# A change to a kernel

A Trainium2 kernel in raw Bass. Each change is traced through the code before it is run; then its result is given, and at the end why.

## The inputs

From the reference program:

~~~python
D_MODEL = 1024
BATCH = 1
SEQ = 256
DEPTH = 2
CHUNK = 64
MEM_LEN = 256
EPS = 1e-6
ROPE_THETA = 10000.0
MIX_WIDTH = D_MODEL // 2
A_HEAD_DIM = 64
A_HEADS = MIX_WIDTH // A_HEAD_DIM
A_KV_HEADS = A_HEADS // 4
A_WINDOW = 128
A_WIN_CHUNKS = A_WINDOW // CHUNK
B_BLOCK = 128
B_GROUPS = 4
B_GROUP_DIM = MIX_WIDTH // B_GROUPS
C_GROUPS = 8
C_CONV = 3
N_BRANCH = 3
X_HEADS = 4
X_HEAD_DIM = D_MODEL // X_HEADS
N_GROUPS = 4
EXPERTS_PER_GROUP = 8
N_EXPERTS = N_GROUPS * EXPERTS_PER_GROUP
TOP_K = 2
EXPERT_FF = D_MODEL // 2
MOE_BLOCK = 128
IN_WIDTHS = (A_HEADS * A_HEAD_DIM, A_KV_HEADS * A_HEAD_DIM, A_KV_HEADS * A_HEAD_DIM,
             MIX_WIDTH, MIX_WIDTH, MIX_WIDTH, MIX_WIDTH, MIX_WIDTH, N_BRANCH * D_MODEL)
IN_TOTAL = (A_HEADS + 2 * A_KV_HEADS) * A_HEAD_DIM + 5 * MIX_WIDTH + N_BRANCH * D_MODEL
kernel_name = 'hybrid_chunk_causal_swa_gmlp_shortconv_hmoe'
_drawn_inputs = setup_inputs
def setup_inputs(seed: int = 0) -> dict:
    key = jax.random.key(seed)
    ks = jax.random.split(key, 27)
    L, D = DEPTH, D_MODEL
    def nrm(k, shape, scale):
        return jax.random.normal(k, shape, jnp.float32) * scale
    return {
        'x': nrm(ks[0], (BATCH, SEQ, D), 1.0),
        'mem': nrm(ks[1], (BATCH, MEM_LEN, D), 1.0),
        'positions': jnp.broadcast_to(jnp.arange(SEQ, dtype=jnp.int32), (BATCH, SEQ)),
        'mix_norm': 1.0 + nrm(ks[2], (L, D), 0.05),
        'w_in': nrm(ks[3], (L, D, IN_TOTAL), D ** -0.5),
        'b_gate': nrm(ks[4], (L, N_BRANCH * D), 0.1),
        'attn_sinks': nrm(ks[5], (L, A_HEADS), 0.5),
        'gmlp_ln_g': 1.0 + nrm(ks[6], (L, MIX_WIDTH), 0.05),
        'gmlp_ln_b': nrm(ks[7], (L, MIX_WIDTH), 0.02),
        'gmlp_w_s': nrm(ks[8], (L, B_GROUPS, B_BLOCK, B_BLOCK), B_BLOCK ** -0.5),
        'gmlp_b_s': 1.0 + nrm(ks[9], (L, B_GROUPS, B_BLOCK), 0.1),
        'conv_w': nrm(ks[10], (L, C_CONV, MIX_WIDTH), C_CONV ** -0.5),
        'w_branch': nrm(ks[11], (L, N_BRANCH, MIX_WIDTH, D), MIX_WIDTH ** -0.5),
        'w_out': nrm(ks[12], (L, D, D), D ** -0.5),
        'xattn_norm': 1.0 + nrm(ks[13], (L, D), 0.05),
        'mem_norm': 1.0 + nrm(ks[14], (L, D), 0.05),
        'w_xq': nrm(ks[15], (L, D, D), D ** -0.5),
        'w_xkv': nrm(ks[16], (L, D, 2 * D), D ** -0.5),
        'w_xo': nrm(ks[17], (L, D, D), D ** -0.5),
        'ffn_norm': 1.0 + nrm(ks[18], (L, D), 0.05),
        'w_router_group': nrm(ks[19], (L, D, N_GROUPS), D ** -0.5),
        'b_router_group': nrm(ks[20], (L, N_GROUPS), 0.01),
        'w_router_expert': nrm(ks[21], (L, D, N_EXPERTS), D ** -0.5),
        'b_router_expert': nrm(ks[22], (L, N_EXPERTS), 0.01),
        'w_expert_in': nrm(ks[23], (L, N_EXPERTS, D, 2 * EXPERT_FF), D ** -0.5),
        'w_expert_out': nrm(ks[24], (L, N_EXPERTS, EXPERT_FF, D), EXPERT_FF ** -0.5),
        'final_norm': 1.0 + nrm(ks[25], (D,), 0.05),
    }
def setup_inputs(seed=0):
    import zlib
    import numpy as np
    out = dict(_drawn_inputs(seed))
    spreads = {}
    factors = {'attn_sinks': 8.0,
     'xattn_norm': 3.108,
     'mem_norm': 3.115,
     'b_router_expert': 2.929,
     'b_router_group': 3.493}
    for name, (base, spread) in spreads.items():
        noise = np.random.default_rng([zlib.crc32(name.encode()), seed]).standard_normal(out[name].shape)
        drawn = base * np.exp(spread * noise) if base else spread * noise
        out[name] = __import__('jax').numpy.asarray(drawn.astype(out[name].dtype))
    for name, factor in factors.items():
        out[name] = (out[name] * factor).astype(out[name].dtype)
    return out
~~~

## The kernel

This version passes the check below. Parts that the changes do not touch are left out, as marked.

~~~python
from contextlib import ExitStack
import numpy as np
import concourse.bass as bass
from concourse import mybir
F32 = mybir.dt.float32
F32R = mybir.dt.float32r
I32 = mybir.dt.int32
ALU = mybir.AluOpType
ACT = mybir.ActivationFunctionType
AX = mybir.AxisListType
P = 128
D = 1024
T = 256
L = 2
KC = D // P
TB = T // P
MW = 512
# ... lines 18 to 24 left out
NEG = -1e30
R = 6
UNIT = 4096
# ... lines 28 to 35 stand in the diff
             + [f"{n}{i}{h}" for h in range(2) for i in range(3) for n in ("gate", "br")]
             + ["wo0", "wo1", "xq0", "xq1", "xo0", "xo1"])
def plan_units():
    number, first_expert, pieces, at = {}, [], [], 0
    for layer in range(L):
        names = [(layer, n) for n in (KV_UNITS if layer == 0 else []) + MIX_UNITS]
        for key in names:
            number[key] = at
            at += 1
            pieces += [key + (h,) for h in range(1 if key[1] == "kv" else 2)]
        pieces += [(layer + 1, n, h) for n in KV_UNITS if layer + 1 < L for h in range(2)]
        first_expert.append(at)
# ... lines 48 to 62 left out
def plan_jobs():
    def jobs(layer, table):
        return [(layer, row[0], i + (row[2] if len(row) > 2 else 0)) for row in table for i in range(row[1])]
    order = jobs(0, [("first", 1), ("mem", 4), ("xk", 2), ("vec", 2), ("memnorm", 1), ("x", 4), ("xk", 1, 2), ("norm0", 1), ("xk", 1, 3), ("xv", 4)])
    for layer in range(L):
# ... lines 68 to 74 stand in the diff
        early = key[0] > 0 and key[1] in ("xk", "xv")
        bank = 6 if early else bank_of.get(key[1], at % 8)
# ... lines 77 to 80 left out
        elif key[1] == "norm0":
# ... lines 82 to 86 left out
        at = bank + 1
    ended = []
    for n, key in enumerate(order):
        if key[1] == "norm0" and key[0] > 0:
# ... lines 91 to 96 stand in the diff
JOB = plan_jobs()
def jobs_before(layer, name, bank):
    keys = list(JOB)
    return sum(JOB[key][0] == bank for key in keys[:keys.index((layer, name, 0))])
def piece_job(layer, unit, half):
    if unit == "kv":
        return JOB[layer, "v", 0]
    if unit[:2] in ("xk", "xv", "wo", "xq", "xo"):
        return JOB[layer, unit[:2], 2 * int(unit[2]) + half]
    return JOB[layer, unit, half]
def trunk(nc, A, out):
    with ExitStack() as ctx:
        def sb(name, shape, dt=F32):
            return ctx.enter_context(nc.sbuf_tensor(name, shape, dt))
        def sem(name):
            return ctx.enter_context(nc.semaphore(name))
        def placed(name, shape, dt=F32):
            at = -(-nc.sbuf_base // 32) * 32
            return sb(name, shape, dt), at
        ring, ring_at = placed("ring", [P, R, UNIT])
        xT = sb("xT", [P, KC, T])
        AW = 10640
        h_hi, hhi_at = placed("h_hi", [P, KC, T], F32R)
        w_hi, whi_at = placed("w_hi", [P, HI, UNIT // 2], F32R)
        hT, hT_at = placed("hT", [P, KC, T])
        assert hT_at == whi_at + 4 * HI * (UNIT // 2)
        spare_unit, spare_at = placed("spare_unit", [P, UNIT])
        arena, arena_at = placed("arena", [P, AW])
        psum = ctx.enter_context(nc.psum_tensor("banks", [P, 8, 512], F32))
# ... lines 126 to 134 left out
        small = sb("small", [P, 96])
# ... lines 136 to 145 left out
        lnt = sb("lnt", [P, 2, MW])
# ... lines 147 to 151 left out
        ident = cst[:, C_ID:C_ID + P]
# ... lines 153 to 166 left out
        def region(at, *shape):
            n = int(np.prod(shape))
            assert at + n <= AW, (at, n)
            return shaped(arena[:, at:at + n], shape)
# ... lines 171 to 222 left out
        vx = region(6528, TB, D)
# ... lines 224 to 232 left out
        tab = region(9562, 64)
        sg = region(9626, P)
# ... lines 235 to 240 stand in the diff
        spare_loaded = [sem(f"spare_loaded{i}") for i in range(4)]
        def expert_place(layer, n):
# ... lines 243 to 250 left out
        S = {n: sem(n) for n in (
            "acc_ready", "units_used", "act_step", "dve_step", "pool_step", "x_loaded", "mem_loaded", "cst_loaded", "small_loaded", "mn_loaded", "rows_loaded", "first_loaded", "ident_loaded", "first_high", "first_split",
# ... lines 253 to 265 left out
        extra_sems = [dict(moe_sems(f"extra{i}"), loaded=sem(f"extra_loaded{i}"), used=sem(f"extra_used{i}")) for i in range(L)]
# ... lines 267 to 282 left out
        def job_begin(pe, layer, name, i=0):
            bank, _, before = JOB[layer, name, i]
            if before:
                pe.wait_ge(bank_free[bank], before)
            return psum[:, bank, :]
        def job_wait(eng, layer, name, i=0):
            bank, ready, _ = JOB[layer, name, i]
            eng.wait_ge(S["acc_ready"], ready)
            return psum[:, bank, :]
        def free(layer, name, i=0):
# ... lines 293 to 295 left out
        def _(sp):
# ... lines 297 to 331 left out
            sp.dma_start(mem_raw, A["mem"][0].rearrange("(t p) d -> p t d", p=P)).then_inc(S["mem_loaded"], 16)
            first = ring[:, 0, 0:KC * 512].rearrange("p (k n) -> p k n", k=KC)
            sp.dma_start(first[:, 0:4, :], source(0, "xk0")[:, 0:4, :]).then_inc(S["first_loaded"], 16)
            sp.dma_start(first[:, 4:8, :], source(0, "xk0")[:, 4:8, :]).then_inc(slot_loaded[0], 16)
# ... lines 336 to 343 stand in the diff
            for name in KV_UNITS[2:]:
                load_dense(0, name)
            def router_loads(layer):
                sp.dma_start(wr[:, :, 0:NG], A["w_router_group"][layer].rearrange("(k p) n -> p k n", p=P)).then_inc(S["wr_loaded"], 16)
                sp.dma_start(wr[:, :, NG:], A["w_router_expert"][layer].rearrange("(k p) n -> p k n", p=P)).then_inc(S["wr_loaded"], 16)
            def gating_loads(layer):
                sp.dma_start(wsr[:, :, :], A["gmlp_w_s"][layer].rearrange("g i j -> i g j")).then_inc(S["ws_loaded"], 16)
                sp.dma_start(lnt[:, 0, :], A["gmlp_ln_g"][layer:layer + 1].broadcast_to([P, MW])).then_inc(S["ln_loaded"], 16)
                sp.dma_start(lnt[:, 1, :], A["gmlp_ln_b"][layer:layer + 1].broadcast_to([P, MW])).then_inc(S["ln_loaded"], 16)
                sp.dma_start(bs[0:1, :], A["gmlp_b_s"][layer].rearrange("g i -> (g i)").unsqueeze(0)).then_inc(S["ln_loaded"], 16)
            for layer in range(L):
                for name in MIX_UNITS[3:] if layer else MIX_UNITS:
                    if name == "u":
                        sp.dma_start(sinks[:, :, :], A["attn_sinks"].unsqueeze(0).broadcast_to([P, L, 8])).then_inc(S["small_loaded"], 16)
                        sp.dma_start(rbias[:, :, 0:NG], A["b_router_group"].unsqueeze(0).broadcast_to([P, L, NG])).then_inc(S["small_loaded"], 16)
                        sp.dma_start(rbias[:, :, NG:], A["b_router_expert"].unsqueeze(0).broadcast_to([P, L, NE])).then_inc(S["small_loaded"], 16)
                        for l in range(L):
                            sp.dma_start(gff[:, l, :].rearrange("p (h k) -> p h k", h=2),
                                         A["ffn_norm"][l].rearrange("(h p k) -> p h k", h=2, p=P)).then_inc(S["gff_loaded"], 16)
                        router_loads(0)
                    if name == "vg":
                        if layer:
                            sp.wait_ge(S["stage_stored0"], 64)
                            sp.wait_ge(S["stage_stored1"], 64)
                            sp.wait_ge(S["acc_ready"], JOB[layer - 1, "moe", 3][1])
                            router_loads(layer)
                        else:
                            sp.wait_ge(S["acc_ready"], JOB[0, "x", 3][1])
                            sp.wait_ge(S["rooted"], 2)
                            sp.wait_ge(S["k_made"], 4)
# ... lines 374 to 379 stand in the diff
                            sp.wait_ge(S["acc_ready"], piece_job(layer, KV_UNITS[-1], 1)[1])
                        sp.dma_start(spare_units[0], w1[R // 3, R % 3]).then_inc(spare_loaded[0], 16)
                u0 = FIRST_EXPERT[layer]
                w1 = A["w_expert_in"][layer].rearrange("e (h p k) n -> e h p (k n)", h=2, p=P)
                w2 = A["w_expert_out"][layer].rearrange("e (p k) n -> e p (k n)", p=P)
# ... lines 385 to 394 left out
                for n in range(R):
# ... lines 396 to 399 left out
                    if n == R - 1 and SPARE[layer] > 1:
                        sp.wait_ge(S["acc_ready"], piece_job(layer, "xo1", 1)[1])
                        spare_load(1)
                        sp.wait_ge(S["ssq_ready"], 4 * (layer + 1))
# ... lines 404 to 428 left out
                X = extra_sems[layer]
# ... lines 430 to 432 left out
                sp.sem_inc(X["used"], 1)
                sp.wait_ge(S["table_ready"], layer + 1)
                count = sp.value_load(tabi[0:1, 32:33], min_val=0, max_val=XB)
                with sp.If(count > 0):
                    with sp.Fori(0, count) as k:
                        e = sp.value_load(tabi[0:1, bass.ds(k, 1)], min_val=0, max_val=NE - 1)
                        sp.wait_ge(X["used"], k + 1)
                        for x in range(3):
                            expert_unit(ring[:, (u1 + x) % R, :], e, x, X["loaded"])
                for name in MIX_UNITS[:3] if layer + 1 < L else []:
                    load_dense(layer + 1, name)
# ... lines 444 to 453 stand in the diff
            pool.memset(ones[:, :], 1.0).then_inc(S["pool_step"], 1)
        @block.scalar
        def _(act):
            steps = [0]
            def link(ins):
                steps[0] += 1
                ins.then_inc(S["act_step"], 1)
                act.wait_ge(S["act_step"], steps[0])
            def post(ins, stage):
                link(ins)
                act.sem_inc(S[stage], 1)
# ... lines 465 to 485 left out
            act.dma_start(cst[:, 0:P], A["cst"][:, 0:P]).then_inc(S["ident_loaded"], 16)
            rows = A["mem_norm"].rearrange("l (r p) -> r l p", p=P)
            act.dma_start(vecrows[ROW_MN:ROW_MN + KC, :, :], rows).then_inc(S["mn_loaded"], 16)
            act.dma_start(cst[:, P:], A["cst"][:, P:]).then_inc(S["cst_loaded"], 16)
            two = lambda acc: acc.rearrange("p (c t) -> p c t", c=2)
            def evac(layer, name, i, dst, signal, func=None, view=two):
                src = view(job_wait(act, layer, name, i))
                post(act.copy(dst, src) if func is None else act.activation(dst, src, func), signal)
                act.sem_inc(free(layer, name, i), 1)
            def root(no, layer, name):
                acc = job_wait(act, layer, name)
                post(act.activation(std, acc[:, 0:T], ACT.Sqrt, bias=small[:, 95:96], scale=1.0 / D), "std_ready")
                act.sem_inc(free(layer, name), 1)
            n_norm, n_full, n_x = [0], [0], [0]
            def token_roots(layer):
                for j in range(4):
                    acc = job_wait(act, layer, "htok", j)
                    post(act.activation(hT[:, 2 * (j % 2):2 * (j % 2) + 2, :], two(acc), ACT.Square, accum_out=ssq[:, j:j + 1]), "ssq_ready")
                act.wait_ge(S["ssq_biased"], layer + 1)
                for tb in range(TB):
                    post(act.activation(rms_tok[:, tb:tb + 1], ssq[:, 2 + tb:3 + tb], ACT.Sqrt, bias=ssq_bias[:, tb:tb + 1],
                                        scale=1.0 / D), "rms_ready")
# ... lines 508 to 516 left out
            def x_high():
                for i in range(4):
                    act.wait_ge(S["h_full"], 4 * n_full[0] + i + 1)
                    post(act.copy(h_hi[:, 2 * i:2 * i + 2, :], hT[:, 2 * i:2 * i + 2, :]), "h_high")
                n_full[0] += 1
            def x_norm(layer, name, split_high):
                x_squares()
                x_root(layer, name)
                if split_high:
                    x_high()
            def memory_high(layer, memory, high, chunks=range(KC)):
                for k in chunks:
                    post(act.activation(high[:, k, :], memory(k), ACT.Copy,
                                        scale=vec[:, layer, ROW_MN + k:ROW_MN + k + 1]), "m_high")
            def v_part(i):
                acc = two(job_wait(act, 0, "xv", i))
                for tb in range(TB):
                    post(act.activation(v_made[:, tb, i * 256:i * 256 + 256], acc[:, tb, :], ACT.Copy,
                                        scale=mem_rstd_tok[:, tb:tb + 1]), "kv_made")
                act.sem_inc(free(0, "xv", i), 1)
            def token_squares(raw, sums, roots):
                for tb in range(TB):
                    link(act.activation(hT[:, 0:4, :].rearrange("p a b -> p (a b)"), raw[:, tb, :], ACT.Square,
                                        accum_out=sums[:, tb:tb + 1]))
# ... lines 541 to 570 left out
            act.sem_inc(free(0, "norm0"), 1)
# ... lines 572 to 590 left out
            for layer in range(L):
# ... lines 592 to 640 left out
                for h in range(2):
                    for i in range(3):
                        for j in range(2):
# ... lines 644 to 647 left out
                            for c in range(2):
                                col = ROW_GATE + i * KC + h * 4 + j * 2 + c
                                link(act.activation(sig[:, j, c * T:(c + 1) * T], acc[:, c * T:(c + 1) * T], ACT.Sigmoid,
                                                    bias=vec[:, layer, col:col + 1]))
# ... lines 652 to 684 left out
                for tb in range(TB):
                    post(act.activation(xrms[:, tb:tb + 1], xsq[:, 2 + tb:3 + tb], ACT.Sqrt, bias=xsq_bias[:, tb:tb + 1],
                                        scale=1.0 / D), "xrms_ready")
# ... lines 688 to 711 left out
                for i in range(4):
# ... lines 713 to 715 left out
                    acc = job_wait(act, layer, "xpv", i)
# ... lines 717 to 721 left out
                act.wait_ge(S["rstd_ready"], layer + 1)
                for j in range(4):
                    half, tb = j // 2, j % 2
                    acc = job_wait(act, layer, "htok", j)
# ... lines 726 to 733 left out
                def next_kv(n):
# ... lines 735 to 740 left out
                    if n in KV_PIECE_IN:
# ... lines 742 to 744 left out
                        stored = S[f"stage_stored{i % 2}"]
                        if kind or i >= 2:
                            act.wait_ge(stored, 16 * (2 * kind + i // 2))
                        evac(layer + 1, ("xk", "xv")[kind], i, two(stage), "kv_made")
                        if kind == 0:
                            act.dma_start(kv_dram[layer + 1, 0][:, i * 512:(i + 1) * 512], stage).then_inc(stored, 16)
                        else:
                            act.dma_start(kv_dram[layer + 1, 1].rearrange("p (t d) -> p t d", t=TB)[:, :, i * 256:(i + 1) * 256],
                                          two(stage)).then_inc(stored, 16)
                act.wait_ge(S["gff_loaded"], 32)
                def experts(Q, turn, ne, after=lambda e: None, banks=GATHER):
                    n0 = turn * ne
                    for k in range(KC):
                        act.wait_ge(Q["gathered"], turn * 4 + (k // 2 + 1))
                        act.activation(xTe[:, k, 0:ne * SL], psum[:, banks[k // 2], k % 2 * T:k % 2 * T + ne * SL], ACT.Copy,
                                       scale=gff[:, layer, k:k + 1]).then_inc(Q["xe_ready"], 1)
                    for e in range(ne):
                        act.wait_ge(Q["gu_ready"], n0 + (e + 1))
                        act.activation(sg, psum[:, 4, (e % 2) * T:(e % 2) * T + P], ACT.Silu).then_inc(Q["silu_ready"], 1)
                        act.wait_ge(Q["swt_turned"], n0 + (e + 1))
                        act.copy(swt, psum[:, 7, 0:T]).then_inc(Q["swt_ready"], 1)
                        after(e)
                base = layer * TURNS
                if layer + 1 < L:
                    for turn in range(TURNS):
                        experts(main_sems, base + turn, EI, lambda e: next_kv(turn * EI + e), GATHER if turn else FIRST_GATHER)
                else:
                    experts(main_sems, base, EI, banks=FIRST_GATHER)
                    with act.Fori(base + 1, base + TURNS) as turn:
                        experts(main_sems, turn, EI)
                act.wait_ge(S["table_ready"], layer + 1)
                count = act.value_load(tabi[0:1, 32:33], min_val=0, max_val=XB)
# ... lines 777 to 785 stand in the diff
            def link(ins):
                steps[0] += 1
                ins.then_inc(S["dve_step"], 1)
                dve.wait_ge(S["dve_step"], steps[0])
            def post(ins, stage):
                link(ins)
                dve.sem_inc(S[stage], 1)
            split = [0]
            def split_to(layer, unit, half, ahead=2):
                while split[0] <= ahead_of(layer, unit, half, ahead):
# ... lines 796 to 802 left out
            two = lambda acc: acc.rearrange("p (c t) -> p c t", c=2)
# ... lines 804 to 806 left out
            n_norm, n_high, n_x, n_sum = [0], [0], [4], [0]
            def pair_sums(*pairs):
                for i in pairs:
                    n_sum[0] += 1
                    dve.wait_ge(S["sq_ready"], n_sum[0])
                    post(dve.tensor_tensor(hT[:, 2 * i, :], hT[:, 2 * i, :], hT[:, 2 * i + 1, :], ALU.add), "sum_ready")
            def norm(col, layer, split_low, invert=True):
                dve.wait_ge(S["std_ready"], n_norm[0] + 1)
                n_norm[0] += 1
                if invert:
                    link(dve.reciprocal(rstd, std))
                else:
                    dve.wait_ge(S["x_ready"], 4)
                for i in range(5):
                    for k in (2 * i, 2 * i + 1) if i < 4 else ():
                        ins = dve.scalar_tensor_tensor(hT[:, k, :], xT[:, k, :], vec[:, layer, col + k:col + k + 1], rstd,
                                                       ALU.mult, ALU.mult)
                        if k % 2:
                            post(ins, "h_full")
                    if i == 2 and not invert:
                        split_to(0, "xv1", 0, ahead=0)
                    if split_low and i:
                        n_high[0] += 1
                        dve.wait_ge(S["h_high"], n_high[0])
                        part = slice(2 * i - 2, 2 * i)
                        post(dve.tensor_tensor(h_lo[:, part, :], hT[:, part, :], h_hi[:, part, :].bitcast(F32), ALU.subtract), "h_ready")
# ... lines 833 to 846 left out
            def k_part(i):
                acc = two(job_wait(dve, 0, "xk", i))
                post(dve.tensor_tensor(k_made[:, 2 * i:2 * i + 2, :], acc, mem_rstd.unsqueeze(1).broadcast_to([P, 2, T]),
                                       ALU.mult), "k_made")
                dve.sem_inc(free(0, "xk", i), 1)
            def token_diag(n, tok, roots, diag):
                dve.wait_ge(S["rooted"], n)
                link(dve.reciprocal(tok, roots))
                for tb in range(TB):
# ... lines 856 to 862 stand in the diff
            def angle_table(dst, ahead):
                C1, C2 = 6.28125, 0.0019350051879882812
                C3 = 2 * np.pi - C1 - C2
                link(dve.tensor_scalar(turns_f, ang, 1.0 / (2 * np.pi), ahead, ALU.mult, ALU.add))
                link(dve.tensor_copy(posrow[:, :], turns_f))
                link(dve.tensor_copy(turns_f, posrow[:, :]))
                link(dve.scalar_tensor_tensor(dst, turns_f, -C1, ang, ALU.mult, ALU.add))
                link(dve.scalar_tensor_tensor(dst, turns_f, -C2, dst, ALU.mult, ALU.add))
                link(dve.scalar_tensor_tensor(dst, turns_f, -C3, dst, ALU.mult, ALU.add))
                if ahead:
                    link(dve.tensor_scalar(dst, dst, np.pi / 2, None, ALU.add))
# ... lines 874 to 878 left out
            acc = job_wait(dve, 0, "first")
            post(dve.tensor_copy(vec[:, 0, 0:KC], acc[:, 0:KC]), "vec_ready")
            dve.sem_inc(free(0, "first"), 1)
            mem_part = lambda k: two(job_wait(dve, 0, "mem", k // 2))[:, k % 2, :]
# ... lines 883 to 893 left out
            for i in range(L):
                acc = job_wait(dve, 0, "vec", i)
                at = KC if i == 0 else 0
# ... lines 897 to 904 left out
            for i in range(4):
                dve.wait_ge(S["mem_ready"], i + 1)
                part = mem_T[:, 2 * i:2 * i + 2, :]
# ... lines 908 to 912 left out
            def add_x(layer, name, i):
                acc = job_wait(dve, layer, name, i)
                dst = xT[:, 2 * i:2 * i + 2, :]
                post(dve.tensor_tensor(dst, dst, two(acc), ALU.add), "x_ready")
                dve.sem_inc(free(layer, name, i), 1)
            for layer in range(L):
# ... lines 919 to 934 left out
                for i in range(3):
                    acc = two(job_wait(dve, layer, "rot", i))
# ... lines 937 to 993 left out
                post(dve.tensor_tensor(vg[:, :, :], vg[:, :, :], lnt[:, 1:2, :].broadcast_to([P, TB, MW]), ALU.add), "vn_ready")
# ... lines 995 to 1014 left out
                post(dve.tensor_tensor(ycT[:, :, :], ycT[:, :, :], cb[:, :, :], ALU.mult), "y_full")
# ... lines 1016 to 1020 left out
                dve.sem_inc(S["y_full"], 1)
# ... lines 1022 to 1029 left out
                def merged_part(i):
                    dve.wait_ge(S["merged_high"], 4 * layer + i + 1)
                    part = slice(2 * i, 2 * i + 2)
# ... lines 1033 to 1091 left out
                def scale(i):
# ... lines 1093 to 1097 left out
                def o_part(i):
                    dve.wait_ge(S["o_high"], 4 * layer + i + 1)
                    acc = job_wait(dve, layer, "xpv", i)
                    part = slice(2 * i, 2 * i + 2)
# ... lines 1102 to 1121 left out
                        post(dve.tensor_scalar(ssq_bias, ssq[:, 0:2], 1.0 / D, EPS, ALU.mult, ALU.add), "ssq_biased")
# ... lines 1123 to 1154 left out
                def token_low(r):
                    half, pair = r // 2, r % 2
                    part = lambda v, tb: v[:, tb, r * T:(r + 1) * T].rearrange("t (k p) -> t k p", k=2)
# ... lines 1158 to 1171 left out
                def experts(Q, turn, ne, build, weigh, after=lambda e: None):
# ... lines 1173 to 1183 left out
                    for e in range(ne):
# ... lines 1185 to 1192 left out
                        dve.tensor_copy(ysb, psum[:, 5, 0:T]).then_inc(Q["y_copied"], 1)
                        after(e)
                base = layer * TURNS
                def weights():
# ... lines 1197 to 1202 left out
                    counts = job_wait(dve, layer, "count")
# ... lines 1204 to 1215 left out
                def main_turn(turn, before=lambda: None, between=lambda: None, after=lambda e: None):
                    def build():
                        Q = main_sems
                        io = iota[:, 1:SL + 1].unsqueeze(1).broadcast_to([P, EI, SL])
                        at = (turn - base) * EI
                        for tb in range(TB):
                            dve.tensor_tensor(sel[:, tb], bc(place[:, tb, bass.ds(at, EI)], SL), io,
                                              ALU.is_equal).then_inc(Q["sel_ready"], 1)
                        before()
                        between()
                    experts(main_sems, turn, EI, build, lambda e: wtok[:, :, bass.ds((turn - base) * EI + e, 1)], after)
# ... lines 1227 to 1229 left out
                def spans():
                    acc = job_wait(dve, layer, "start")
# ... lines 1232 to 1242 left out
                def table():
                    acc = job_wait(dve, layer, "table")
# ... lines 1245 to 1256 left out
                else:
                    with dve.Fori(base + 1, base + TURNS) as turn:
                        main_turn(turn)
                count = dve.value_load(tabi[0:1, 32:33], min_val=0, max_val=XB)
                with dve.If(count > 0):
                    with dve.Fori(0, count) as k:
                        e = dve.value_load(tabi[0:1, bass.ds(k, 1)], min_val=0, max_val=NE - 1)
                        b = dve.value_load(tabi[0:1, bass.ds(k + 16, 1)], min_val=0, max_val=7)
                        def build():
                            Q = extra_sems[layer]
                            for tb in range(TB):
                                dve.tensor_tensor(sel[:, tb, 0, :], place[:, tb, bass.ds(e, 1)].broadcast_to([P, SL]),
                                                  iota[:, bass.ds(b * SL + 1, SL)], ALU.is_equal).then_inc(Q["sel_ready"], 1)
# ... lines 1270 to 1283 stand in the diff
                ins.then_inc(S["acc_ready"], 1)
            def turn_in(name, src, loaded):
                pe.wait_ge(S[loaded], 16)
                for i in range(4):
                    acc = job_begin(pe, 0, name, i)
                    for c in range(2):
                        for tb in range(TB):
                            d = (2 * i + c) * P
                            ins = pe.transpose(acc[:, c * T + tb * P:c * T + (tb + 1) * P], src[:, tb, d:d + P], ident)
                    done(ins)
            n_norm = [0]
            def norm(layer, name):
                acc = job_begin(pe, layer, name)
                for i in range(4):
                    pe.wait_ge(S["sum_ready"], 4 * n_norm[0] + i + 1)
                    ins = pe.matmul(acc[:, 0:T], ones[:, :], hT[:, 2 * i, :], start=i == 0, stop=i == 3)
                done(ins)
                n_norm[0] += 1
# ... lines 1302 to 1305 left out
            def three(acc, w, x, kc, stationary, moving, waits=None):
# ... lines 1307 to 1314 left out
            def dense(layer, unit, job, x, kc=KC, i0=0, waits=None, halves=(0, 1)):
                for half in halves:
                    w = piece(layer, unit, half)
                    acc = job_begin(pe, layer, job, i0 + half)
                    for c in range(2):
                        ins = three(acc[:, c * T:(c + 1) * T], w, x, kc, lambda a, k: w[a][:, k, c * P:(c + 1) * P],
                                    lambda b, k: x[b][:, k, :], waits if half == 0 and c == 0 else None)
                    done(ins)
            def dense_by_parts(layer, unit, job, x, waits, i0=0):
                w, acc = {}, {}
                for part, half in ((0, 0), (1, 0), (0, 1), (1, 1), (2, 0), (2, 1), (3, 0), (3, 1)):
                    if half == 0:
                        waits(part)
# ... lines 1328 to 1330 left out
                    for c in range(2):
                        for k in (2 * part, 2 * part + 1):
                            for n, (a, b) in enumerate(((0, 0), (0, 1), (1, 0))):
                                ins = pe.matmul(acc[half][:, c * T:(c + 1) * T], w[half][a][:, k, c * P:(c + 1) * P], x[b][:, k, :],
                                                start=c == 0 and k == 0 and n == 0, stop=k == KC - 1 and n == 2,
                                                skip_group_check=True)
# ... lines 1337 to 1365 left out
            acc = job_begin(pe, 0, "first")
            done(pe.transpose(acc[:, 0:KC], vecrows[0:KC, 0, :], ident[0:KC, 0:KC]))
# ... lines 1368 to 1370 left out
            acc = job_begin(pe, 0, "xk", 0)
            for c in range(2):
                ins = three(acc[:, c * T:(c + 1) * T], w, m, KC, lambda a, k: w[a][:, k, c * P:(c + 1) * P],
                            lambda b, k: m[b][:, k, :], first_part if c == 0 else None)
# ... lines 1375 to 1381 stand in the diff
            pe.wait_ge(S["pool_step"], 1)
            token_norm("memnorm", mem_diag, 0)
            turn_in("x", x_raw, "x_loaded")
            dense(0, "xk1", "xk", m, i0=2, halves=(0,))
            token_norm("norm0", x_diag, TB)
# ... lines 1387 to 1389 left out
            for layer in range(L):
                if layer:
                    norm(layer, "norm0")
# ... lines 1393 to 1419 left out
                for i in range(4):
                    g, p = i // 2, i % 2
                    acc = job_begin(pe, layer, "s", i).rearrange("p (h k) -> p h k", h=4)
                    for half in range(2):
                        c = 2 * p + half
                        for hp in range(2):
                            q = qT[:, 2 * g + hp, c * 64:(c + 1) * 64]
                            rows = slice(half * 64, half * 64 + 64)
# ... lines 1428 to 1452 left out
                pe.wait_ge(S["vn_ready"], layer + 1)
# ... lines 1454 to 1580 left out
                def tables():
# ... lines 1582 to 1594 left out
                def experts(Q, turn, ne, slot_wait, slot_done, unit, small_jobs=(), between=lambda e: None):
# ... lines 1596 to 1628 left out
                    for e in range(ne):
# ... lines 1630 to 1643 left out
                        for k in range(4):
                            for j in range(4):
                                ins = pe.matmul(psum[32 * j:32 * j + 32, 5, 0:T], hhT[:, k * SL:(k + 1) * SL],
# ... lines 1647 to 1651 left out
                        ins.then_inc(Q["y_done"], 1)
                        pe.wait_ge(Q["y_copied"], n0 + (e + 1))
# ... lines 1654 to 1661 stand in the diff
                    return ins
                base = layer * TURNS
# ... lines 1664 to 1669 left out
                def main_turn(turn, small_jobs=(), between=lambda e: None):
                    first = bool(small_jobs)
                    def slot_wait(e, x):
                        per = 3 * EI // R
                        u, slot = expert_place(layer, 3 * e + x + (0 if first else 3 * EI))
                        if u is None:
                            pe.wait_ge(spare_loaded[slot], 16 * sum(n > slot for n in SPARE[:layer + 1]))
                        elif first:
                            pe.wait_ge(slot_loaded[slot], 16 * (u // R + 1))
                        else:
                            pe.wait_ge(slot_loaded[slot], turn * (16 * per) + 16 * (u // R + 1 - (base + 1) * per))
                    experts(main_sems, turn, EI, slot_wait, unit_done, lambda e, x: unit(e, x, first), small_jobs, between)
                if layer + 1 < L:
                    main_turn(base, (starts, tables), next_kv)
# ... lines 1684 to 1690 stand in the diff
                pe.drain().then_inc(X["sel_used"], 1)
                pe.wait_ge(S["table_ready"], layer + 1)
                count = pe.value_load(tabi[0:1, 32:33], min_val=0, max_val=XB)
                u1 = FIRST_EXPERT[layer] + 3 * NE - SPARE[layer]
                with pe.If(count > 0):
                    with pe.Fori(0, count) as k:
                        def unit(e, x):
                            return ring[:, (u1 + x) % R, :]
                        def slot_wait(e, x):
                            pe.wait_ge(X["loaded"], k * 48 + 48)
                        def slot_done(ins):
                            pass
                        experts(X, k, 1, slot_wait, slot_done, unit).then_inc(X["used"], 1)
                for j in range(4):
# ... lines 1705 to 1717 stand in the diff
        'w_expert_in', 'w_expert_out', 'final_norm']
def constants():
# ... lines 1720 to 1727 left out
    half = 32
# ... lines 1729 to 1734 left out
def kernel(**inputs):
# ... lines 1736 to 1744 left out
    aps["cst"] = nc.dram_tensor("in_cst", (P, C_END), F32, kind="ExternalInput").ap()
# ... lines 1746 to 1749 left out
~~~

## The check

Each version is built for the chip and then run in the instruction-level simulator with its race detector on. The run must end, and the outputs must be finite and agree with the reference within bounds. A version can fail by a data race, a semaphore race, a deadlock, NaN or inf, wrong values, a read of memory that it has not written, or a refusal by the build. The simulator fills memory that was never written with NaN and refuses most reads of bytes that still belong to an earlier tile.

## Change 1, to the kernel above

~~~diff
--- before.py
+++ after.py
@@ -28,8 +28,8 @@
 SPARE = (4, 4)
 EI = 8
 TURNS = NE // EI
-ROW_MN, ROW_MIX, ROW_GATE, ROW_CONV, ROW_XN, ROW_FF, ROW_FIN = 0, 8, 16, 40, 52, 60, 68
-ROWS = 76
+ROW_MN, ROW_MIX, ROW_GATE, ROW_CONV, ROW_XN, ROW_FF = 0, 8, 16, 40, 52, 60
+ROWS = 68
 C_ID, C_TRI, C_ROT, C_SWAP, C_RSW, C_INV, C_IOTA, C_IDX, C_THR, C_END = 0, 128, 256, 384, 512, 640, 641, 898, 899, 906
 KV_UNITS = ["xk0", "xk1", "xv0", "xv1"]
 MIX_UNITS = (["q", "kv", "u", "vg", "cx", "cb", "cc"]
@@ -68,7 +68,6 @@
         order += jobs(layer, ([("norm0", 1)] if layer else []) + MIX_JOBS)
         order += jobs(layer, [("moe", 4), ("place", 1), ("count", 1), ("start", 1), ("table", 1)])
         order += jobs(layer + 1, KV_JOBS) if layer + 1 < L else []
-    order += jobs(L, [("norm0", 1), ("out", 4)])
     bank_of = {"xo": (0, 1, 4, 0), "htok": (5, 7, 2, 3), "router": 6, "moe": None, "place": 4, "count": 6, "start": 6, "table": 6}
     plan, used, at, held = {}, [0] * 8, 0, 0
     for key in order:
@@ -91,6 +90,7 @@
             ended += [(key[0] - 1, "moe", i) for i in range(4)]
         if key[1] != "moe":
             ended.append(key)
+    ended += [(L - 1, "moe", i) for i in range(4)]
     for n, key in enumerate(ended):
         plan[key][1] = n + 1
     return plan
@@ -235,6 +235,10 @@
         hh = region(9754, P)
         hhT = region(9882, P)
         sel = over("sel", arena_at, 10016, TB, EI, SL)
+        final_row = lnt.rearrange("p a b -> p (a b)")
+        y_final = region(0, TB, D)
+        final_sq, final_sum = small[:, 48:56], small[:, 56:58]
+        final_rms, final_rstd = small[:, 66:68], small[:, 68:70]
         ysb = stat[:, 0:T]
         swt = stat[:, T:2 * T]
         slot_loaded = [sem(f"slot_loaded{i}") for i in range(R)]
@@ -336,8 +340,7 @@
             load_dense(0, KV_UNITS[1])
             sp.dma_start(x_raw, A["x"][0].rearrange("(t p) d -> p t d", p=P)).then_inc(S["x_loaded"], 16)
             for src, at in ((A["mix_norm"], ROW_MIX), (A["b_gate"], ROW_GATE), (A["conv_w"].rearrange("l k n -> l (k n)"), ROW_CONV),
-                            (A["xattn_norm"], ROW_XN), (A["ffn_norm"], ROW_FF),
-                            (A["final_norm"].unsqueeze(0).broadcast_to([L, D]), ROW_FIN)):
+                            (A["xattn_norm"], ROW_XN), (A["ffn_norm"], ROW_FF)):
                 rows = src.rearrange("l (r p) -> r l p", p=P)
                 sp.dma_start(vecrows[at:at + rows.shape[0], :, :], rows).then_inc(S["rows_loaded"], 16)
             sp.dma_start(posrow[:, :], A["positions"].broadcast_to([P, T])).then_inc(S["rows_loaded"], 16)
@@ -374,6 +377,9 @@
                             sp.wait_ge(S["angles"], 2)
                         gating_loads(layer)
                     load_dense(layer, name)
+                    if name == "wo1" and layer == L - 1:
+                        sp.wait_ge(S["vn_ready"], L)
+                        sp.dma_start(final_row, A["final_norm"].unsqueeze(0).broadcast_to([P, D])).then_inc(S["rows_loaded"], 16)
                     if name == "xq0":
                         w1 = A["w_expert_in"][layer].rearrange("e (h p k) n -> e h p (k n)", h=2, p=P)
                         if layer:
@@ -444,10 +450,10 @@
                 sp.wait_ge(X["used"], count + 1)
                 for x in range(3) if layer + 1 < L else []:
                     sp.sem_inc(slot_loaded[(u1 + x) % R], 16)
-            for i in range(4):
-                sp.wait_ge(S["out_ready"], i + 1)
-                sp.dma_start(out[0].rearrange("(t p) d -> t p d", p=P)[i % 2, :, (i // 2) * 512:(i // 2) * 512 + 512],
-                             arena[:, i * 512:(i + 1) * 512]).then_inc(S["stored"], 16)
+            for half in range(2):
+                sp.wait_ge(S["out_ready"], half + 1)
+                part = slice(half * 512, half * 512 + 512)
+                sp.dma_start(out[0].rearrange("(t p) d -> t p d", p=P)[0, :, part], y_final[:, 0, part]).then_inc(S["stored"], 16)
             sp.wait_ge(S["stored"], 64)
         @block.gpsimd
         def _(pool):
@@ -777,9 +783,22 @@
                 with act.If(count > 0):
                     with act.Fori(0, count) as k:
                         experts(extra_sems[layer], k, 1)
-            x_norm(L, "norm0", False)
-            for i in range(4):
-                evac(L, "out", i, arena[:, i * 512:(i + 1) * 512], "out_ready", view=lambda a: a)
+            link(act.activation(small[:, 58:59], small[:, 95:96], ACT.Sqrt))
+            for j in range(4):
+                acc = two(job_wait(act, L - 1, "moe", j))
+                if j == 2:
+                    act.wait_ge(S["y_full"], 2 * L + 2)
+                for tb in range(TB):
+                    act.activation(hT[:, 2 * j + tb, :], acc[:, tb, :], ACT.Square,
+                                   accum_out=final_sq[:, 4 * tb + j:4 * tb + j + 1]).then_inc(S["ssq_ready"], 1)
+            act.wait_ge(S["ssq_biased"], L + 1)
+            link(act.activation(final_rms, final_sum, ACT.Sqrt, bias=small[:, 95:96], scale=1.0 / D))
+            act.sem_inc(S["rms_ready"], 1)
+            act.wait_ge(S["rstd_ready"], L + 1)
+            for half in range(2):
+                part = slice(half * 512, half * 512 + 512)
+                link(act.activation(y_final[:, 1, part], y_final[:, 1, part], ACT.Copy, scale=final_rstd[:, 1:2]))
+                act.dma_start(out[0].rearrange("(t p) d -> t p d", p=P)[1, :, part], y_final[:, 1, part]).then_inc(S["stored"], 16)
         @block.vector
         def _(dve):
             steps = [0]
@@ -856,7 +875,7 @@
                     post(dve.tensor_scalar(diag[:, tb * P:(tb + 1) * P], ident, tok[:, tb:tb + 1], None, ALU.mult), "diag_ready")
             ang, turns_f = lnt[:, 0, T:2 * T], lnt[:, 1, 0:T]
             def angle_rows():
-                dve.wait_ge(S["rows_loaded"], 16 * 7)
+                dve.wait_ge(S["rows_loaded"], 16 * 6)
                 dve.wait_ge(S["cst_loaded"], 16)
                 link(dve.tensor_copy(ang, posrow[:, :]))
                 link(dve.tensor_scalar(ang, ang, inv, None, ALU.mult))
@@ -1270,14 +1289,26 @@
                         experts(extra_sems[layer], k, 1, build, lambda _: wtok[:, :, bass.ds(e, 1)])
                 if layer + 1 < L:
                     split_to(layer + 1, "q", 0, ahead=0)
-                for i in range(4):
-                    add_x(layer, "moe", i)
-                    if i:
-                        pair_sums(i - 1)
-                pair_sums(3)
-                if layer + 1 < L:
+                    for i in range(4):
+                        add_x(layer, "moe", i)
+                        if i:
+                            pair_sums(i - 1)
+                    pair_sums(3)
                     split_to(layer + 1, "q", 1, ahead=0)
-            norm(ROW_FIN, 0, False)
+            dve.wait_ge(S["rows_loaded"], 16 * 7)
+            for j in (2, 3, 0, 1):
+                acc = two(job_wait(dve, L - 1, "moe", j))
+                if j == 0:
+                    dve.wait_ge(S["ssq_ready"], 4 * L + 4)
+                part = slice(j * T, (j + 1) * T)
+                post(dve.tensor_tensor(y_final[:, :, part], acc, final_row[:, part].unsqueeze(1).broadcast_to([P, TB, T]), ALU.mult), "y_full")
+            dve.wait_ge(S["ssq_ready"], 4 * L + 8)
+            post(dve.tensor_reduce(final_sum, final_sq.rearrange("p (t j) -> p t j", t=TB), AX.X, ALU.add), "ssq_biased")
+            dve.wait_ge(S["rms_ready"], 2 * L + 1)
+            post(dve.reciprocal(final_rstd, final_rms), "rstd_ready")
+            for half in range(2):
+                part = slice(half * 512, half * 512 + 512)
+                post(dve.tensor_scalar(y_final[:, 0, part], y_final[:, 0, part], final_rstd[:, 0:1], None, ALU.mult), "out_ready")
         @block.tensor
         def _(pe):
             def done(ins):
@@ -1375,7 +1406,7 @@
             done(ins)
             dense(0, "xk0", "xk", m, halves=(1,))
             pe.wait_ge(S["cst_loaded"], 16)
-            pe.wait_ge(S["rows_loaded"], 16 * 7)
+            pe.wait_ge(S["rows_loaded"], 16 * 6)
             for layer in range(L):
                 acc = job_begin(pe, 0, "vec", layer)
                 done(pe.transpose(acc[:, 0:ROWS], vecrows[:, layer, :], ident[0:ROWS, 0:ROWS]))
@@ -1654,8 +1685,10 @@
                         pe.wait_ge(Q["swt_ready"], n0 + (e + 1))
                         for c in range(2):
                             for j in range(4):
-                                ins = pe.matmul(psum[:, j, c * T:(c + 1) * T], ysb[32 * j:32 * j + 32, c * P:(c + 1) * P],
-                                                swt[32 * j:32 * j + 32, :], start=False, stop=False,
+                                rows = slice(32 * j, 32 * j + 32)
+                                part = slice(c * P, (c + 1) * P)
+                                stationary, moving = (ysb[rows, part], swt[rows, :]) if layer + 1 < L else (swt[rows, part], ysb[rows, :])
+                                ins = pe.matmul(psum[:, j, c * T:(c + 1) * T], stationary, moving, start=False, stop=False,
                                                 skip_group_check=True, tile_position=(32 * j, 0))
                                 if c == 0 and j == 0:
                                     slot_done(ins)
@@ -1684,7 +1717,15 @@
                     for turn in range(1, TURNS):
                         main_turn(base + turn, between=lambda e: next_kv(turn * EI + e))
                 else:
-                    main_turn(base, (starts, tables))
+                    def add_tokens(e):
+                        if e >= 4:
+                            j = e - 4
+                            for tb in range(TB):
+                                for c in range(2):
+                                    at = tb * T + c * P
+                                    pe.matmul(psum[:, j, at:at + P], xT[:, 2 * j + c, tb * P:(tb + 1) * P], ident,
+                                              start=False, stop=False, skip_group_check=True)
+                    main_turn(base, (starts, tables), add_tokens)
                     with pe.Fori(base + 1, base + TURNS) as turn:
                         main_turn(turn)
                 X = extra_sems[layer]
@@ -1705,13 +1746,6 @@
                     row = slice(32 * j, 32 * j + 1)
                     done(pe.matmul(psum[:, j, 0:2], zero[row, :], iota[row, 0:2], start=False, stop=True, skip_group_check=True,
                                    tile_position=(32 * j, 0)))
-            norm(L, "norm0")
-            for i in range(4):
-                pe.wait_ge(S["h_full"], 4 * (n_norm[0] + 1) - (2, 0)[i // 2])
-                acc = job_begin(pe, L, "out", i)
-                for c in range(4):
-                    ins = pe.transpose(acc[:, c * P:(c + 1) * P], hT[:, 4 * (i // 2) + c, (i % 2) * P:(i % 2 + 1) * P], ident)
-                done(ins)
 _INS = ['x', 'mem', 'positions', 'mix_norm', 'w_in', 'b_gate', 'attn_sinks', 'gmlp_ln_g', 'gmlp_ln_b',
         'gmlp_w_s', 'gmlp_b_s', 'conv_w', 'w_branch', 'w_out', 'xattn_norm', 'mem_norm', 'w_xq', 'w_xkv',
         'w_xo', 'ffn_norm', 'w_router_group', 'b_router_group', 'w_router_expert', 'b_router_expert',
~~~

### Trace

1. Hunks, in order.
- `ROW_FIN` goes and `ROWS` falls from 76 to 68.
- The jobs of layer L (`norm0`, `out`) go, and the last layer's four `moe` keys are appended to `ended`.
- New views: `final_row` on `lnt`, `y_final` on arena columns 0:2048, and `small` columns 48:58 and 66:70.
- SP loads one row array fewer at the start. It loads `final_row` after `wo1` of layer 1, and it stores only token block 0.
- ACT gets squares, a root, a scaling and two stores.
- DVE loses the last `add_x`, `pair_sums` and `norm`, and gets a scaled evacuation, a reduce, a reciprocal and a scaling. Two `rows_loaded` waits become 96.
- PE swaps stationary and moving operands in the last layer, adds `add_tokens`, and loses the final norm and transposes.

2. `rows_loaded`. The early DMAs are mix_norm, b_gate, conv_w, xattn_norm, ffn_norm and positions: 6 × 16 = 96, which both changed waits name. The seventh comes from the `final_row` load, so DVE's last wait is 112. Could the seventh help to meet 96 early? It is issued after `sp.wait_ge(S["vn_ready"], L)`. That value needs layer 1's gating, which DVE reaches only after its own 96 wait. This closes, and 112 is the full total, as the Trainium skill's DMA page asks.

3. `lnt` as `final_row`. The printed readers are `ang` and `turns_f` (start of the kernel) and the layer norm. The last printed read is `lnt[:, 1:2, :]`, whose post raises `vn_ready`. PE waits `vn_ready` for `layer + 1`, so one increment per layer, and 2 means that layer 1's read is complete. Gating loads of layer 1 were issued at `vg` and were needed by that read. Can SP block for ever there? Layer 1's vn needs `vg` and the gating loads, both issued earlier on SP. `wo1` is later in `MIX_UNITS` than the gate and branch units, so nothing that vn needs stands behind the wait. The shape is [P, 1024] from `final_norm` [1, D] broadcast.

4. Job plan. `ended` now closes with table of layer 1, then moe 0 to 3. On PE the final `done(... psum[:, j, 0:2] ...)` calls come after the experts, the tables and the extras, in order j = 0..3. The readiness values match. Layer 0's moe keys are still added at `norm0` of layer 1. Nobody raises `bank_free` for the last moe, and no later `job_begin` exists.

5. Operand swap. Before: out[dim, token] with `ysb` columns c*P as stationary and 256 tokens moving. Now: stationary `swt[rows, part]` (K = 32, M = 128 tokens of block c), moving `ysb[rows, :]` (256 dims of group j). The output is `psum[:, j, c*T:(c+1)*T]`, token block c by dims 256j..256j+255. Sizes are 128 × 256 fp32, two of them per 2 KiB bank. Row tile 32j matches the start partition of both operands. The extras use the same `experts`, so the layout agrees there. `slot_done(ins)` stays on the first matmul, and the last reader of `ysb` and `swt` is still this group.

6. `add_tokens`. For e = 4: j = 0, tb = 0, c = 0 gives out columns 0:128 = `xT[:, 0, 0:128]`.T @ ident, tokens by dims 0..127. For e = 7, tb = 1, c = 1: bank 3, columns 384:512, chunk 7, tokens 128:256, dims 896..1023, that is j*T + c*P. `turn_in` puts dim (2i + c)*128 + p into chunk 2i + c, so the dims agree. It is passed only to the first turn, so x is added once.

7. Does the sum accumulate or overwrite? By the PSUM page of the Trainium skill a matmul without `first_mm` adds where the bit is set. Experts 0 to 3 have already written both halves of each bank on all 128 partitions with `start=False`, so the bits are set by e = 4. How the banks are first opened is among the left-out lines and is unchanged. The experts of later turns add to the same columns.

8. Is `xT` complete when PE reads it? The printed writer after the mixers is `add_x` on DVE, posting `x_ready`. The last layer no longer writes `xT` after the experts. The `htok` jobs are squared for the token sums, so they carry the unnormalised tokens. Their PE code and its waits are left out, but the expert inputs derive from them, which puts the residual before the first expert. No printed later write meets this read.

9. PSUM sharing at the end. ACT reads banks 0 and 1, then waits `y_full` ≥ 2L + 2 = 6. DVE reads banks 2 and 3, then waits `ssq_ready` ≥ 4L + 4 = 12. `y_full` holds 2 per printed layer body (one post, one `sem_inc`), thus 4 before, and 6 after j = 2, 3. `ssq_ready` holds 4 per layer from `token_roots`, thus 8, then 12 after ACT's j = 0, 1. Neither wait depends on the other's second half, so there is no cycle. After the exchange ACT is on 2, 3 and DVE on 0, 1: no bank is read by both at once. PE's write to bank 3 could overlap ACT on bank 0, which is a different bank. DVE enters bank 2 only after `done` of j = 2.

10. Remaining counts. ACT's eight squares bring `ssq_ready` to 16 = 4L + 8, which DVE awaits before the reduce. `ssq_biased` goes to 3, `rms_ready` from 4 to 5 = 2L + 1, `rstd_ready` to 3. Each wait has one producer engine, and engine-attached increments fire on completion.

11. Arithmetic. `final_sq` column 4*tb + j viewed "(t j)" reduces over j to [P, 2]. The root uses scale 1/D and the same `small[:, 95:96]` bias as `root`. y = acc × final_norm, then × 1/rms per token: the RMS norm. DVE has one PSUM input (`acc`) and one SBUF input.

12. `y_final` on arena 0:2048. It may lie over expert scratch or spare weights. DVE first writes after `acc_ready` of moe 2, and PE runs that after all expert matmuls. The two engines' in-place scalings touch different token blocks. ACT's follows `rstd_ready`, itself after all four `y_full` posts. `hT` as square output is likewise written after moe 0 is complete.

13. Stores. SP issues 2 and ACT issues 2: 64, the final wait. Each follows its scaling, by `out_ready` or by `link`. ACT covers rows 128..255, SP 0..127.

14. `small` columns. The owners of columns 48:70 are left out. Only column 58 is written before any wait on the moe results; the rest come after them. Nothing printed shows a clash. Likewise the name `rows` becomes local in PE's `experts`, many of whose other lines are left out.

15. Weighing. No printed line yields a fault. The riskiest new access is DVE and ACT sharing banks 0 to 3, closed by `act.wait_ge(S["y_full"], 2 * L + 2)` and `dve.wait_ge(S["ssq_ready"], 4 * L + 4)`. What remains open is the unseen use of `small` and of `lnt` in left-out lines. The forecast is a pass.

Verdict before the run: it passes the check (chance of passing: 82 in 100).

### Result

The version passed the check. It also gave the right result on a Trainium2 chip.

## Why change 1 passed

A near version failed with a data race:

~~~text
PsumBankConflict: PSUM bank conflict (core 0): Activation READ(banks) and the earlier DVE READ(banks) both use PSUM bank 0, partitions 0-31, and nothing orders them: the earlier instruction is DVE instruction #899 and engine Activation is only synchronized with DVE instructions through #898.
Prior Instruction I-5820 : DVE TensorTensor wait:S[acc_ready]>=219 out=[dt.float32@arena_set:[[10640, 128], [1024, 2], [1, 256]]] in=[dt.float32@banks_set:[[4096, 128], [1, 512]], dt.float32@lnt_set:[[1024, 128], [0, 2], [1, 256]]] op=AluOpType.mult  update:S[dve_step]++1
[cut]
~~~

From that version to this one:

~~~diff
--- before.py
+++ after.py
@@ -787,4 +787,6 @@
             for j in range(4):
                 acc = two(job_wait(act, L - 1, "moe", j))
+                if j == 2:
+                    act.wait_ge(S["y_full"], 2 * L + 2)
                 for tb in range(TB):
                     act.activation(hT[:, 2 * j + tb, :], acc[:, tb, :], ACT.Square,
@@ -1295,8 +1297,10 @@
                     split_to(layer + 1, "q", 1, ahead=0)
             dve.wait_ge(S["rows_loaded"], 16 * 7)
-            for j in range(4):
+            for j in (2, 3, 0, 1):
                 acc = two(job_wait(dve, L - 1, "moe", j))
+                if j == 0:
+                    dve.wait_ge(S["ssq_ready"], 4 * L + 4)
                 part = slice(j * T, (j + 1) * T)
-                link(dve.tensor_tensor(y_final[:, :, part], acc, final_row[:, part].unsqueeze(1).broadcast_to([P, TB, T]), ALU.mult))
+                post(dve.tensor_tensor(y_final[:, :, part], acc, final_row[:, part].unsqueeze(1).broadcast_to([P, TB, T]), ALU.mult), "y_full")
             dve.wait_ge(S["ssq_ready"], 4 * L + 8)
             post(dve.tensor_reduce(final_sum, final_sq.rearrange("p (t j) -> p t j", t=TB), AX.X, ALU.add), "ssq_biased")
~~~

The easiest place to break is the end, where ACT squares and DVE scales the same four PSUM banks. `job_wait` orders each only behind PE.

In the near version both engines ran `for j in range(4)`. DVE had only `link`, which ACT never waits on. The message shows that clash: DVE's TensorTensor read of bank 0 (`acc_ready` >= 219, an input from lnt) against an Activation READ of bank 0, with ACT synchronized only through #898 and the DVE read being #899. The ACT instruction is likely the `ACT.Square` of j = 0. Two reads suffice: the PSUM page says that two engines on one bank and quadrant collide, reads against reads included.

Here DVE takes `(2, 3, 0, 1)` and ACT 0, 1, 2, 3. `act.wait_ge(S["y_full"], 2 * L + 2)` needs 6: 4 from the two layers, 2 from DVE's j = 2, 3. `dve.wait_ge(S["ssq_ready"], 4 * L + 4)` needs 12: 8 from `token_roots`, 4 from ACT's squares at j = 0, 1. Each first half needs nothing from the other's second half, so no deadlock follows. DVE's `post` waits for its own completion before `sem_inc`, and ACT's increments are attached to the squares.

The trace in hindsight. The forecast was right. Step 9 decided it, and its 6 and 12 recount correctly. Step 10 is loose at "engine-attached increments fire on completion": that fits only the eight squares. `ssq_biased`, `rms_ready` and `rstd_ready` are raised by a separate `sem_inc`, made safe by the preceding `link` wait. Its values 16, 3, 5 and 3 are correct.

Steps 7 and 8 rest on left-out lines for how the banks are opened, when `between` is called, and when `xT` is complete. Step 14 rests on unseen owners of the `small` columns, and step 3 on unseen uses of `lnt`. The pass settles these doubts for the simulator, and the correct result on a chip agrees.

To carry over. When two of ScalarE and VectorE are made to read the same PSUM banks, check for an order between them per bank, since a shared wait on PE gives none. If they swap halves, count both semaphores and check that neither first half waits on the other's second half.
